# A change to a kernel

A Trainium2 kernel in raw Bass. Each change is traced through the code before it is run; then its result is given, and at the end why.

## The inputs

From the reference program:

~~~python
D_MODEL = 1024
BATCH = 1
SEQ = 256
DEPTH = 2
N_A = DEPTH // 2
N_B = DEPTH - N_A
D_FF = 2816
D_RNN = 1280
N_GATE_BLOCKS = 5
GATE_BW = D_RNN // N_GATE_BLOCKS
CONV_WIDTH = 4
LRU_C = 8.0
N_HEADS = 16
HEAD_DIM = D_MODEL // N_HEADS
DILATION_PAIRS = ((128, 1), (512, 4), (2048, 16))
N_GROUPS = len(DILATION_PAIRS)
DEEPNORM_ALPHA = float((2 * DEPTH) ** 0.25)
DEEPNORM_BETA = float((8 * DEPTH) ** -0.25)
LN_EPS = 1e-5
NEG_INF = -1e30
N_META = 16
CHUNK = 128
PAD = (-N_META) % CHUNK
RET_HEADS = 4
RET_DK = 48
RET_DV = 96
RET_QK = RET_HEADS * RET_DK
RET_W = RET_HEADS * RET_DV
POOL_WINDOWS = (2, 4, 8, 16)
POOL_GROUP = 64
POOL_W = len(POOL_WINDOWS) * POOL_GROUP
FOX_HEADS = 6
FOX_DH = 64
FOX_W = FOX_HEADS * FOX_DH
D_MIX = RET_W + POOL_W + FOX_W
IN_SPLITS = (RET_QK, RET_QK, RET_W, RET_W, POOL_W, FOX_W, FOX_W, FOX_W, FOX_HEADS)
D_IN = sum(IN_SPLITS)
D_FF_2 = -(-8 * D_MODEL // (3 * 256)) * 256
ROPE_BASE = 10000.0
NEG_INF_2 = -1e30
def setup_inputs(seed=0):
    out = dict(first_inputs(seed))
    for name, value in second_inputs(seed + 1).items():
        if name != "x":
            out[name + "_2"] = value
    return out
def setup_inputs(seed=0):
    import zlib
    import numpy as np
    out = dict(_drawn_inputs(seed))
    spreads = {}
    factors = {'rg_conv_b': 5.294,
     'rg_gate_b': 8.0,
     'ln_emb_g_2': 5.212,
     'ln_emb_b_2': 5.05,
     'ret_gn_g_2': 8.0,
     'ln1_g_2': 3.87,
     'ln1_b_2': 3.765,
     'ln2_g_2': 4.111,
     'ln2_b_2': 3.903}
    for name, (base, spread) in spreads.items():
        noise = np.random.default_rng([zlib.crc32(name.encode()), seed]).standard_normal(out[name].shape)
        drawn = base * np.exp(spread * noise) if base else spread * noise
        out[name] = __import__('jax').numpy.asarray(drawn.astype(out[name].dtype))
    for name, factor in factors.items():
        out[name] = (out[name] * factor).astype(out[name].dtype)
    return out
~~~

## The kernel

This version passes the check below. Parts that the changes do not touch are left out, as marked.

~~~python
import numpy as np
import concourse.bass as bass
from concourse import mybir
P = 128
D = 1024
KD = D // P
SEQ = 256
META = 16
TOK = SEQ + META
FF = 2816
KF = FF // P
HALF_F = KF // 2
RNN = 1280
KR = RNN // P
# ... lines 15 to 20 stand in the diff
GROUPS = 3
PAIRS = HEADS // 2
HD = 64
DILATIONS = ((128, 1), (512, 4), (2048, 16))
SCORES = P + SEQ
RET_HEADS, RET_DK, RET_DV = 4, 48, 96
HALF_DK = RET_DK // 2
POOL_WINDOWS = (2, 4, 8, 16)
POOL_PAD = max(POOL_WINDOWS)
FOX_HEADS, FOX_W = 6, 384
LOGIT_ROW = RET_DV
LAYERS_2 = 2
# ... lines 33 to 38 stand in the diff
QT_AT = (0, 112, 208)
KEY_COLS = tuple(TOK - a for a in QT_AT)
KEY_AT = (0, TOK, TOK + KEY_COLS[1])
KEYS_ALL = sum(KEY_COLS)
FOX_COLS = tuple(a + n for a, n in zip(QT_AT, QT))
# ... lines 44 to 51 left out
C_CB = C_CW + CONV * KR
C_GB = C_CB + KR
# ... lines 54 to 68 left out
class Stage:
    def __init__(self, name, chunks, tiles, units):
        self.name, self.chunks, self.tiles, self.units = name, chunks, tiles, units
        self.cols = tiles * P
        self.n0 = self.u0 = 0
# ... lines 74 to 82 left out
    for st in s:
        st.n0, st.u0 = n, u
# ... lines 85 to 90 left out
def build(nc, x_in, meta_in, par_in, con_in, bias_in, con2_in, poolw_in, weights, out):
    fp32, fp32r = mybir.dt.float32, mybir.dt.float32r
    ALU, ACT = mybir.AluOpType, mybir.ActivationFunctionType
    AX = mybir.AxisListType
# ... lines 95 to 106 left out
    raw = [place(f"raw{i}", [CHUNK]) for i in range(SLOTS)]
    whi = [place(f"whi{i}", [CHUNK], fp32r) for i in range(SLOTS)]
    wlo = [place(f"wlo{i}", [CHUNK], fp32r) for i in range(SLOTS)]
# ... lines 110 to 115 left out
    sq = place("sq", [KD, TOK])
# ... lines 117 to 125 left out
    sums = place("sums", [2, TOK])
# ... lines 127 to 132 left out
    sgate = place("sgate", [2, TOK])
# ... lines 134 to 145 left out
    qT = place("qT", [2, GROUPS, SEQ])
# ... lines 147 to 187 left out
    psum = nc.psum_tensor("psum", [P, 8, 512], fp32)
    ps = psum.__enter__()
    sems = []
    def sem(name):
        s = nc.semaphore(name)
        sems.append(s)
        return s.__enter__()
# ... lines 195 to 200 left out
    raw_landed = [sem(f"raw_landed{i}") for i in range(SLOTS)]
    w_hi_done = sem("w_hi_done")
    w_lo_done = sem("w_lo_done")
    chunk_used = sem("chunk_used")
# ... lines 205 to 208 left out
    gate_done = sem("gate_done")
    h_hi_done = sem("h_hi_done")
    h_ready = sem("h_ready")
    mean_done = sem("mean_done")
    shift_done = sem("shift_done")
# ... lines 214 to 219 stand in the diff
    sq_done = sem("sq_done")
    var_ready = sem("var_ready")
    std_done = sem("std_done")
    rstd_done = sem("rstd_done")
    spread = sem("spread")
# ... lines 225 to 258 left out
    fx_done = sem("fx_done")
# ... lines 260 to 285 left out
    def steps(eng, count, body, start=0, done=0):
# ... lines 287 to 295 left out
        for s in range(SLOTS * full, count):
            body(s // SLOTS, s % SLOTS)
    def at(st, i, j):
        return SLOTS * i + (st.n0 + j), (st.n0 + j) % SLOTS, i + (st.n0 + j) // SLOTS
    def ahead(st, i, j):
        cols = st.cols
        if isinstance(i, int) and SLOTS * i + j + AHEAD >= st.chunks:
            if st.next is None:
                return None
            cols = st.next.cols
        return *at(st, i, j + AHEAD), cols
    norms = [("out0", SEQ, "x"), ("rg_out", SEQ, "x"), ("out1", SEQ, "x"), ("out2", SEQ, "x"),
             ("o", SEQ, "x"), ("out3", SEQ, "y"), ("emb", TOK, "x"), ("mixo0", TOK, "x"),
             ("out4", TOK, "x"), ("mixo1", SEQ, "x"), ("out5", SEQ, "y")]
    norm_no = {name: n for n, (name, _, _) in enumerate(norms)}
    version, versions = {"start": 0}, 1
    for name, _, kind in norms:
        if kind == "x":
# ... lines 314 to 317 left out
    now = "start"
    for st in stages:
        x_of[st.name] = version[now]
        if st.name in norm_no:
            now = st.name if st.name in version else "emb"
# ... lines 323 to 328 stand in the diff
    h_base = [KF * f for f in range(6)]
    @block.sync
    def _(sp):
        def load(st, i, j, first=False):
            n, slot, _ = at(st, i, j)
            if not first:
                sp.wait_ge(w_lo_done, n - SLOTS + 1)
            sp.dma_start(raw[slot][:, 0:st.cols], weights[st.name][SLOTS * i + j]).then_inc(raw_landed[slot], 16)
        for st in stages:
            start = 0
            if st.n0 == 0:
# ... lines 340 to 360 left out
            full = st.chunks // SLOTS
# ... lines 362 to 367 left out
            for s in range(SLOTS * full, st.chunks):
# ... lines 369 to 374 left out
    def _(pe):
        def products(slot, tile, hi, lo, bank, T, start, stop, rows=P):
            w = slice(tile * P, (tile + 1) * P)
            nc.tensor.matmul(acc(bank, T), whi[slot][0:rows, w], hi, start=start, stop=False)
            nc.tensor.matmul(acc(bank, T), whi[slot][0:rows, w], lo, start=False, stop=False)
            return nc.tensor.matmul(acc(bank, T), wlo[slot][0:rows, w], hi, start=False, stop=stop)
        def x_tile(k, T):
            return x_hi[:, k, tok0(T):TOK], x_lo[:, k, tok0(T):TOK]
        def from_x(st, i, j, bank, behind, arriving=False):
            T = tokens[st.name]
            n, slot, _ = at(st, i, j)
            pe.wait_ge(acc_free, behind)
            pe.wait_ge(w_lo_done, n + 1)
            for k in range(KD):
                if arriving:
# ... lines 390 to 413 stand in the diff
            first = isinstance(i, int) and i == 0
            todo = [k for k in range(tiles) if not (begun and first and j < 2 and k in begun)]
            if len(todo) == tiles:
                pe.wait_ge(acc_free, SLOTS * i + (st.u0 + j - 3))
                pe.wait_ge(w_lo_done, at(st, i, j)[0] + 1)
# ... lines 419 to 422 left out
            last.then_inc(chunk_used, 1)
            shift(st, i, j)
        def h_products(st, i, j, k, start, stop):
            T = tokens[st.name]
# ... lines 427 to 429 left out
        def begin(st, j, k):
            if k == 0:
                pe.wait_ge(acc_free, st.u0)
                pe.wait_ge(w_lo_done, st.n0 + j + 1)
            h_products(st, 0, j, k, k == 0, False)
        def keep_warm(count):
            for _ in range(count):
                nc.tensor.matmul(acc(7, SEQ), h_hi[:, 0, 0:P], h_hi[:, 0, 0:SEQ], start=True, stop=True)
        def shift(st, i, j):
            if isinstance(i, int) and i == 0 and j == (2 if st.chunks == 2 * KD else 1):
                T = tokens[st.name]
                pe.wait_ge(inputs_in, 32)
                pe.wait_ge(acc_free, st.u0 + 1)
                nc.tensor.matmul(acc(7, T), ones_d, r[:, 0, tok0(T):TOK], start=True, stop=True).then_inc(shift_done, 1)
        def ffn(f):
            st = by_name[f"in{f}"]
            all_from_x(st, lambda i, j: 2 * i + (st.u0 + j // 2 - 1))
            so = by_name[f"out{f}"]
            T = tokens[so.name]
            def half(i, j):
                n, slot, _ = at(so, i, j)
                if j % 2 == 0:
                    pe.wait_ge(acc_free, 2 * i + (so.u0 + j // 2 - 1))
                pe.wait_ge(w_lo_done, n + 1)
                for t in range(HALF_F):
# ... lines 455 to 457 left out
                    last = products(slot, t, h_hi[:, k, 0:T], h_lo[:, k, 0:T], j // 2, T, k == 0, k == KF - 1)
                last.then_inc(chunk_used, 1)
                shift(so, i, j)
            steps(pe, so.chunks, half, start=1)
        def layer_norm(name):
            n = norm_no[name]
            T = norms[n][1]
# ... lines 465 to 467 left out
            def means(tile, first=False, last=False):
                return nc.tensor.matmul(acc(4, T), ones_d, tile[:, t], start=first, stop=last)
            def token_means(tile, col, last=False):
                for m, c in enumerate(starts):
                    ins = nc.tensor.matmul(ps[:, 5, col + m:col + m + 1], tile[:, c:c + P], ones_d[:, 0:1],
                                           start=not started, stop=last and m == len(starts) - 1, skip_group_check=True)
                    started.append(1)
                return ins
            if name == "emb":
                pe.wait_ge(xc_done, 4 * n)
                for k in range(KD):
# ... lines 479 to 487 stand in the diff
                token_means(sums[:, 0, :], 0)
                token_means(sums[:, 1, :], 4)
                pe.wait_ge(acc_free, by_name[name].u0 + by_name[name].units)
                means(r[:, KD - 1, :], last=True).then_inc(mean_done, 1)
                token_means(r[:, KD - 1, :], 0)
                pe.wait_ge(sq_done, KD * (n + 1))
                ins = token_means(sq[:, KD - 1, :], 4, True)
            ins.then_inc(stat_done, 1)
            keep_warm(6)
            pe.wait_ge(rstd_done, n + 1)
            for m, c in enumerate(starts):
                ins = nc.tensor.matmul(ps[:, 6, c - starts[0]:c - starts[0] + P], rstd_t[:, m:m + 1].broadcast_to([P, P]),
                                       ident, start=True, stop=True)
            ins.then_inc(spread, 1)
            keep_warm(12)
# ... lines 503 to 511 stand in the diff
                    c = dense.index(s)
                    from_x(st, i, j, c % 4, st.u0 + (dense[c - 4] + 1 if c >= 4 else 0))
                    continue
                n, slot, _ = at(st, i, j)
                pe.wait_ge(w_lo_done, n + 1)
                if b:
                    pe.wait_ge(acc_free, st.u0 + RG_ORDER.index(("gate", b - 1)) + 1)
                pe.wait_ge(u_ready, 2 * b + 2)
                for m in range(4):
                    for k in range(2):
                        c = KR + 2 * b + k
                        last = products(slot, 2 * m + k, h_hi[:, c, 0:SEQ], h_lo[:, c, 0:SEQ], 4 + m, SEQ, k == 0, k == 1)
                last.then_inc(chunk_used, 1)
# ... lines 525 to 533 left out
            steps(pe, so.chunks, lambda i, j: from_h(so, i, j, KR, ready=ready, begun=early))
        def keys_values():
            st = by_name["kv"]
            all_from_x(st, lambda i, j: SLOTS * i + (st.u0 + j - 3))
            pe.wait_ge(acc_free, st.u0 + st.units)
            for t in range(2):
                for m in range(KD):
                    last = nc.tensor.transpose(ps[:, 4 + 2 * t + m // 4, (m % 4) * P:(m % 4 + 1) * P],
                                               sq[:, m, t * P:(t + 1) * P], ident)
            last.then_inc(vT_done, 1)
        def attention():
            st = by_name["q"]
            pe.wait_ge(acc_free, st.u0)
# ... lines 547 to 555 stand in the diff
                if a:
                    pe.wait_ge(biased, a)
                for g in range(GROUPS):
                    nc.tensor.matmul(ps[:, 2 + g, 0:P], qT[rows, hp % 2, g, 0:P], kT[rows, hp, 0:P], start=True, stop=True)
                    last = nc.tensor.matmul(ps[:, 2 + g, P:SCORES], qT[rows, hp % 2, g, P:SEQ], kT[rows, hp, :],
                                            start=True, stop=True)
                last.then_inc(scored, 1)
            def transposed(a):
# ... lines 564 to 566 left out
                for n in range(SCORES // P):
                    last = nc.tensor.transpose(ps[:, 5, n * P:(n + 1) * P], s_at[:, a % 2, 0, n * P:(n + 1) * P], ident)
                last.then_inc(pT_done, 1)
            def values(a):
                hp, e = a // 2, a % 2
                o = ps[HD * e:HD * (e + 1), 6 + hp % 2, :]
# ... lines 573 to 576 left out
                nc.tensor.matmul(o[:, 0:SEQ], v_tok[:, 0, col], pT[:, a % 2, 0:SEQ], start=True, stop=False)
                nc.tensor.matmul(o[:, P:SEQ], v_tok[:, 1, col], pT[:, a % 2, SEQ:SEQ + P],
                                 start=False, stop=True).then_inc(pv_done, 1)
            so, early = by_name["o"], range(PAIRS - 2)
            for hp in range(PAIRS + 2):
                a, b, behind = 2 * hp - 2, 2 * hp - 1, 2 * hp - 3
# ... lines 583 to 592 left out
                if hp >= 2:
                    transposed(behind)
# ... lines 595 to 599 left out
                if hp >= 2:
                    values(behind)
# ... lines 602 to 610 left out
            steps(pe, so.chunks, lambda i, j: from_h(so, i, j, KD, ready=lambda k: pe.wait_ge(at_ready, k + 1), begun=early))
        def hybrid(l):
            st = by_name[f"mix{l}"]
            pe.wait_ge(acc_free, st.u0)
            pe.wait_ge(con2_landed, 16 * (SLOTS + 1))
# ... lines 616 to 624 stand in the diff
            def fox_scores(h):
                rows = slice(HD * (h % 2), HD * (h % 2 + 1))
                if h == 0:
                    pe.wait_ge(c_done, l + 1)
                    pe.wait_ge(acc_free, st.u0 + FOX0 + 6)
# ... lines 630 to 635 left out
                for q, (bank, c) in enumerate(((b, 0), (b, FOX_AT[1]), (b + 1, 0))):
                    n = FOX_COLS[q]
                    o = ps[0:QT[q], bank, c:c + n]
# ... lines 639 to 642 left out
            def fox_transposed(h):
# ... lines 644 to 646 left out
                for k in range(3):
                    for q in range(k, 3):
                        to, c = KEY_AT[k] + QT_AT[q] - QT_AT[k], FOX_AT[q] + QT_AT[k]
                        last = nc.tensor.transpose(ps[0:QT[k], 4, to:to + QT[q]], s_fox[0:QT[q], b, c:c + QT[k]],
# ... lines 651 to 709 left out
            for s in range(WIN_TILES):
                tile(s)
                n = s - GATE0
                if n == 0:
                    pe.wait_ge(acc_free, st.u0 + VR0 + 3)
# ... lines 715 to 735 left out
            for h in range(FOX_HEADS):
                if h + 1 < FOX_HEADS:
                    fox_scores(h + 1)
                if h == 0:
                    pe.wait_ge(acc_free, st.u0 + WIN_TILES)
# ... lines 741 to 754 left out
            steps(pe, so.chunks, lambda i, j: from_h(so, i, j, MIX_K, ready=ready, begun=early))
        pe.wait_ge(zeros, 1)
        for _ in range(8):
            nc.tensor.matmul(acc(7, SEQ), sums[:, 0, 0:P], sums[:, 0, 0:SEQ], start=True, stop=True)
# ... lines 759 to 771 left out
        layer_norm("emb")
# ... lines 773 to 776 left out
            layer_norm(f"out{4 + l}")
    @block.scalar
    def _(act):
        own = [0]
        def link(ins):
            own[0] += 1
            ins.then_inc(act_step, 1)
            act.wait_ge(act_step, own[0])
        def round_chunk(n, slot, rnd, cols):
            act.wait_ge(raw_landed[slot], 16 * rnd + 16)
            if not isinstance(n, int) or n >= SLOTS:
                act.wait_ge(chunk_used, n - SLOTS + 1)
            nc.scalar.activation(whi[slot][:, 0:cols], raw[slot][:, 0:cols], ACT.Copy).then_inc(w_hi_done, 1)
        def next_chunk(st, i, j):
            a = ahead(st, i, j)
            if a:
                round_chunk(*a)
        def round_ahead(st, i, j):
            if st.name in behind_norm and isinstance(i, int) and i == 0:
                if j >= 2:
                    next_chunk(st, i, j)
                n, t = last_norm
                for k in range((0, 0, 3, 6)[j], (0, 3, 6, KD)[j]):
                    nc.scalar.activation(ax[:, k, t], r[:, k, t], ACT.Identity, scale=ALPHA,
                                         bias=ab[:, KD * n + k:KD * n + k + 1]).then_inc(ax_done, 1)
            else:
                next_chunk(st, i, j)
        last_norm = []
        def before_norm(st):
            nc.scalar.activation(spare[:, :], eps[:, :], ACT.Sqrt)
            if st.next:
                round_chunk(*ahead(st.next, 0, 0))
        def start():
            round_chunk(0, 0, 0, stages[0].cols)
            for k in range(KD):
                act.wait_ge(x_landed[k // (KD // 2)], 16)
                nc.scalar.activation(x_hi[:, k, META:TOK], r[:, k, META:TOK], ACT.Copy).then_inc(x_hi_done, 1)
                if k == 1:
                    round_chunk(1, 1, 0, stages[0].cols)
            act.wait_ge(par_landed, 16)
            nc.scalar.activation(ab[:, :], par[:, C_B:C_B + N_LN * KD], ACT.Copy, scale=ALPHA)
            link(nc.scalar.activation(lser[:, 0, :], par[:, C_LAM:C_LAM + KR], ACT.Abs))
            nc.scalar.activation(lser[:, 1, :], lser[:, 0, :], ACT.Exp, scale=-1.0).then_inc(ser_e, 1)
        def first_ax(half):
            for k in range(KD // 2 * half, KD // 2 * (half + 1)):
                nc.scalar.activation(ax[:, k, META:TOK], r[:, k, META:TOK], ACT.Copy, scale=ALPHA).then_inc(ax_done, 1)
        def ffn(f):
            st = by_name[f"in{f}"]
            T = tokens[st.name]
            def step(i, j):
                round_ahead(st, i, j)
                if f == 0 and isinstance(i, int) and i and j % 2:
                    first_ax(j // 2)
                if j % 2 == 0:
                    p = 2 * i + j // 2
                    act.wait_ge(chunk_used, SLOTS * i + (st.n0 + j + 1))
                    act.wait_ge(acc_free, 2 * i + (st.u0 + j // 2 - 1))
                    nc.scalar.activation(sgate[:, j // 2, 0:T], acc(j, T), ACT.Silu).then_inc(gate_done, 1)
            steps(act, st.chunks, step, start=1)
            so = by_name[f"out{f}"]
            def out_step(i, j):
                round_ahead(so, i, j)
# ... lines 839 to 843 left out
        def square(st, i, j):
            T = tokens[st.name]
# ... lines 846 to 848 left out
            if isinstance(i, int) and i + j == 1:
                act.wait_ge(shifted, norm_stages.index(st.name) + 1)
                nc.scalar.activation(sq[:, 0, t], r[:, 0, t], ACT.Square).then_inc(sq_done, 1)
            act.wait_ge(acc_free, i + (st.u0 + j + 1))
            nc.scalar.activation(sq[:, i + j, t], r[:, i + j, t], ACT.Square).then_inc(sq_done, 1)
# ... lines 854 to 863 left out
        def layer_norm(name):
            n = norm_no[name]
            _, T, kind = norms[n]
            t = slice(tok0(T), TOK)
            nt = len(token_starts(T))
            if name == "emb":
                for k in range(KD):
                    act.wait_ge(xc_done, 4 * n + k // 2 + 1)
                    nc.scalar.activation(sq[:, k, :], r[:, k, :], ACT.Square).then_inc(sq_done, 1)
            act.wait_ge(stat_done, n + 1)
            if name == "emb":
                nc.scalar.activation(std_t[:, 0:nt], ps[:, 5, 4:4 + nt], ACT.Sqrt, bias=eps[:, 0:1]).then_inc(std_done, 1)
            else:
                ns = norm_stages.index(name)
                nc.scalar.activation(msq[:, 0:nt], ps[:, 5, 0:nt], ACT.Square).then_inc(msq_done, 1)
                act.wait_ge(var_ready, ns + 1)
                nc.scalar.activation(std_t[:, 0:nt], var_t[:, 0:nt], ACT.Sqrt, bias=eps[:, 0:1]).then_inc(std_done, 1)
# ... lines 881 to 884 left out
            for k in range(KD):
                act.wait_ge(xn_done, KD * n + k + 1)
                if kind == "x":
                    nc.scalar.activation(x_hi[:, k, t], r[:, k, t], ACT.Identity, bias=b(k)).then_inc(x_hi_done, 1)
                else:
                    nc.scalar.activation(r[:, k, t], r[:, k, t], ACT.Identity, bias=b(k)).then_inc(y_done, 1)
            last_norm[:] = n, t
        def recurrent():
            st = by_name["rg"]
            col = lambda c, k: par[:, c + k:c + k + 1]
            def round_u(m):
                act.wait_ge(conv_done, m + 1)
                nc.scalar.activation(h_hi[:, KR + m, 0:SEQ], uc[:, m, :], ACT.Copy).then_inc(u_hi_done, 1)
# ... lines 898 to 911 left out
            def gelu(part):
                first, end = H_PARTS[part]
                act.wait_ge(acc_free, st.u0 + RG_ORDER.index(("y", end - 1)) + 1)
                nc.scalar.activation(ybr[:, first:end, :], ybr[:, first:end, :], ACT.Gelu_apprx_tanh).then_inc(gelu_done, 1)
            def round_result(part):
                first, end = H_PARTS[part]
                act.wait_ge(rg_prod, part + 1)
# ... lines 919 to 925 stand in the diff
                    round_u(KR - 1)
                if s and RG_ORDER[s - 1][0] == "gate":
                    b = RG_ORDER[s - 1][1]
                    act.wait_ge(spc_done, 1)
                    act.wait_ge(acc_free, st.u0 + s)
                    tanh(2 * b)
                    tanh(2 * b + 1)
                if kind == "y":
# ... lines 934 to 944 left out
                act.wait_ge(chunk_used, st.n0 + s + 1)
                if kind == "u":
                    bank = acc((m % 4), SEQ)
                    if m >= 2:
                        act.wait_ge(conv_done, m - 1)
                    nc.scalar.activation(upad[:, m % 2, CONV - 1:], bank, ACT.Copy).then_inc(u_raw, 1)
                    nc.scalar.activation(uc[:, m, :], bank, ACT.Identity, scale=col(C_CW, (CONV - 1) * KR + m),
                                         bias=col(C_CB, m)).then_inc(acc_free, 1)
                elif kind == "gate":
                    for d in range(2):
                        nc.scalar.activation(dec[:, 2 * m + d, :], acc(4 + d, SEQ), ACT.Sigmoid, bias=col(C_GB, 2 * m + d))
                    for d in range(2):
                        last = nc.scalar.activation(ybr[:, 2 * m + d, :], acc(6 + d, SEQ), ACT.Sigmoid,
                                                    bias=col(C_GB, KR + 2 * m + d))
                    last.then_inc(acc_free, 1)
                else:
                    act.wait_ge(iu_done, m // 2 + 1)
                    nc.scalar.activation(ybr[:, m, :], acc((KR + m) % 4, SEQ), ACT.Copy).then_inc(acc_free, 1)
# ... lines 963 to 966 left out
        def keys_values():
            st = by_name["kv"]
            for s in range(2 * KD):
                round_ahead(st, s // SLOTS, s % SLOTS)
                act.wait_ge(chunk_used, st.n0 + s + 1)
                dst = kT[:, s, :] if s < KD else sq[:, s - KD, 0:SEQ]
                nc.scalar.activation(dst, acc(s % SLOTS, SEQ), ACT.Copy).then_inc(acc_free, 1)
            act.wait_ge(vT_done, 1)
            for t in range(2):
                for half in range(2):
                    nc.scalar.activation(v_tok[:, t, 512 * half:512 * half + 512], ps[:, 4 + 2 * t + half, :],
                                         ACT.Copy).then_inc(v_copied, 1)
        def attention():
            st = by_name["q"]
            def query(s):
                round_ahead(st, s // SLOTS, s % SLOTS)
                act.wait_ge(chunk_used, st.n0 + s + 1)
# ... lines 984 to 990 stand in the diff
                b = a % 2
                nc.scalar.activation(s_at[:, b, :, 0:P], s_at[:, b, :, 0:P], ACT.Exp,
                                     bias=nmax[:, b, 0:1], accum_out=den[:, b, 0:1])
                nc.scalar.activation(s_at[:, b, :, P:], s_at[:, b, :, P:], ACT.Exp,
                                     bias=nmax[:, b, 1:2], accum_out=den[:, b, 1:2]).then_inc(probs, 1)
            def copy_transposed(a):
# ... lines 997 to 999 left out
                nc.scalar.activation(pT[:, a % 2, :], ps[:, 5, 0:SCORES], ACT.Copy).then_inc(pT_copied, 1)
            def round_output(hp):
                act.wait_ge(pv_done, 2 * hp + 2)
                nc.scalar.activation(h_hi[:, hp, 0:SEQ], acc(6 + hp % 2, SEQ), ACT.Copy).then_inc(at_hi, 1)
            for hp in range(PAIRS + 2):
                a, b, behind = 2 * hp - 2, 2 * hp - 1, 2 * hp - 3
# ... lines 1006 to 1009 left out
                if hp >= 2:
                    copy_transposed(behind)
# ... lines 1012 to 1018 left out
                    query(3 * hp + 2)
                if 1 <= hp <= PAIRS:
                    exps(b)
            squares(by_name["o"])
        def hybrid(l):
            st = by_name[f"mix{l}"]
# ... lines 1025 to 1031 stand in the diff
                elif s < GATE0:
                    dst, scale = vr[:, s - VR0, :], 1.0
# ... lines 1034 to 1041 stand in the diff
                    if s == POOL0:
                        act.wait_ge(up_zero, l + 1)
                    dst, scale = up[:, s - POOL0, POOL_PAD:], 1.0
                elif s < FOX0 + 3:
                    dst, scale = qf[:, s - FOX0, :], float(HD) ** -0.5
# ... lines 1047 to 1050 left out
                nc.scalar.activation(dst, src, ACT.Copy, scale=scale).then_inc(acc_free, 1)
            def exps(h):
                act.wait_ge(nmax_done, HEADS + f0 + h + 1)
                b = h % 2
                for q, (c, n, m) in enumerate(zip(FOX_AT, FOX_COLS, QT)):
                    last = nc.scalar.activation(s_fox[0:m, b, c:c + n], s_fox[0:m, b, c:c + n], ACT.Exp,
                                                bias=nmax_f[0:m, b, q:q + 1], accum_out=den_f[0:m, b, q:q + 1])
                last.then_inc(probs, 1)
            def copy_transposed(h):
# ... lines 1060 to 1062 left out
                for k in range(3):
                    c = slice(KEY_AT[k], KEY_AT[k] + KEY_COLS[k])
                    last = nc.scalar.activation(pT_fox[0:QT[k], h % 2, c], ps[0:QT[k], 4, c], ACT.Copy)
                last.then_inc(pT_copied, 1)
            def round_output(hp):
                act.wait_ge(pv_done, HEADS + f0 + 2 * hp + 2)
                nc.scalar.activation(h_hi[:, RET_HEADS + 2 + hp, :], acc(5, TOK), ACT.Copy).then_inc(at_hi, 1)
            def copy_values(n, dst, banks):
                cols = FOX_W
                act.wait_ge(vt2_done, 2 * l + n + 1)
                for t in range(3):
                    last = nc.scalar.activation(dst[0:QT[t], t, 0:cols], ps[0:QT[t], banks[t], 0:cols], ACT.Copy)
# ... lines 1075 to 1077 left out
            for s in range(WIN_TILES):
# ... lines 1079 to 1083 left out
                if 3 <= n < 3 + RET_HEADS:
                    h = n - 3
                    act.wait_ge(ret_o, RET_HEADS * l + h + 1)
                    nc.scalar.activation(osb[hd, h, :], ps[hd, out_bank[h], 0:TOK], ACT.Copy).then_inc(ret_osb, 1)
# ... lines 1088 to 1093 left out
                if n == 6:
                    act.wait_ge(acc_free, st.u0 + POOL0)
                    nc.scalar.activation(gsb[:, :, :], gsb[:, :, :], ACT.Silu).then_inc(silu2, 1)
                if n == 9:
                    act.wait_ge(ret_var, RET_HEADS * (l + 1))
                    nc.scalar.activation(std4[0:RET_HEADS, :], ps[0:RET_HEADS, 2, 0:TOK], ACT.Sqrt,
                                         bias=eps[0:RET_HEADS, 0:1]).then_inc(ret_std, 1)
# ... lines 1101 to 1136 left out
    def _(dve):
        own = [0]
        def link(ins):
            own[0] += 1
            ins.then_inc(dve_step, 1)
            dve.wait_ge(dve_step, own[0])
        V = nc.vector
        f = lambda ap: ap.bitcast(fp32)
        def rest_of_chunk(n, slot, rnd, cols):
            dve.wait_ge(w_hi_done, n + 1)
            V.tensor_tensor(wlo[slot][:, 0:cols], raw[slot][:, 0:cols], f(whi[slot][:, 0:cols]),
                            ALU.subtract).then_inc(w_lo_done, 1)
        def rest_ahead(st, i, j):
            if st.name in behind_norm and isinstance(i, int) and i + j == 0:
                return
            a = ahead(st, i, j)
            if a:
                rest_of_chunk(*a)
# ... lines 1155 to 1165 left out
        def start():
            V.memset(sums[:, :, :], 0.0).then_inc(zeros, 1)
            link(V.memset(eps[:, :], LN_EPS))
            dve.sem_inc(acc_free, SLOTS)
            rest_of_chunk(0, 0, 0, stages[0].cols)
            for k in range(KD):
                dve.wait_ge(x_hi_done, k + 1)
                V.tensor_tensor(x_lo[:, k, META:TOK], r[:, k, META:TOK], f(x_hi[:, k, META:TOK]),
                                ALU.subtract).then_inc(x_ready, 1)
# ... lines 1175 to 1187 left out
        def ffn(fn):
            st = by_name[f"in{fn}"]
            T = tokens[st.name]
            h0 = h_base[fn]
            def step(i, j):
# ... lines 1193 to 1195 left out
                if j % 2:
                    b = j // 2
                    p = 2 * i + b
                    dve.wait_ge(chunk_used, SLOTS * i + (st.n0 + j + 1))
                    dve.wait_ge(gate_done, 2 * i + (KF * fn + b + 1))
                    V.tensor_tensor(prod[:, b, 0:T], sgate[:, b, 0:T], acc(j, T), ALU.mult).then_inc(acc_free, 1)
                    dve.wait_ge(acc_free, 2 * i + (st.u0 + b + 1))
                    V.tensor_copy(h_hi[:, p, 0:T], prod[:, b, 0:T]).then_inc(h_hi_done, 1)
                    dve.wait_ge(h_hi_done, 2 * i + (h0 + b + 1))
                    V.tensor_tensor(h_lo[:, p, 0:T], prod[:, b, 0:T], f(h_hi[:, p, 0:T]),
                                    ALU.subtract).then_inc(h_ready, 1)
# ... lines 1207 to 1217 left out
        def add_tile(st, i, j, bank, chunks_used, scale):
            T = tokens[st.name]
# ... lines 1220 to 1223 left out
            def less_shift(tile, signal):
                return V.scalar_tensor_tensor(tile, acc(7, T), float(-KD), tile, ALU.mult, ALU.add).then_inc(signal, 1)
            def add_square(late):
                dve.wait_ge(sq_done, i + (KD * norm_no[st.name] + j - late + 1))
                return V.tensor_tensor(sums[:, 1, t], sums[:, 1, t], sq[:, i + (j - late), t], ALU.add)
            if isinstance(i, int) and m == 1:
# ... lines 1230 to 1232 left out
                V.tensor_tensor(sums[:, 0, t], sums[:, 0, t], r[:, 0, t], ALU.add)
# ... lines 1234 to 1236 left out
            if last:
                link(add_square(2))
# ... lines 1239 to 1241 left out
            if last and st.next:
                rest_of_chunk(*ahead(st.next, 0, 0))
            dve.wait_ge(chunk_used, chunks_used)
            V.scalar_tensor_tensor(r[:, m, t], acc(bank, T), scale, ax[:, m, t], ALU.mult, ALU.add).then_inc(acc_free, 1)
            if not first and not last:
                dve.wait_ge(acc_free, i + (st.u0 + j + 1))
                V.tensor_tensor(sums[:, 0, t], sums[:, 0, t], r[:, m, t], ALU.add)
        def add_to_ax(st):
            new_sums(st)
            def step(i, j):
                rest_ahead(st, i, j)
                add_tile(st, SLOTS * i, j, j, SLOTS * i + (st.n0 + j + 1), 1.0)
            steps(dve, st.chunks, step)
        def layer_norm(name):
            n = norm_no[name]
            _, T, kind = norms[n]
            t = slice(tok0(T), TOK)
            nt = len(token_starts(T))
# ... lines 1260 to 1269 stand in the diff
                dve.wait_ge(msq_done, ns + 1)
                V.tensor_tensor(var_t[:, 0:nt], ps[:, 5, 4:4 + nt], msq[:, 0:nt], ALU.subtract).then_inc(var_ready, 1)
            dve.wait_ge(std_done, n + 1)
            V.reciprocal(rstd_t[:, 0:nt], std_t[:, 0:nt]).then_inc(rstd_done, 1)
            if name != "emb":
# ... lines 1275 to 1279 left out
            for k in range(KD + 1):
                if k == 2 and name != "emb":
# ... lines 1282 to 1284 left out
                if k < KD:
                    V.scalar_tensor_tensor(r[:, k, t], r[:, k, t], par[:, C_G + KD * n + k:C_G + KD * n + k + 1],
                                           acc(6, T), ALU.mult, ALU.mult).then_inc(xn_done, 1)
                if k and kind == "x":
                    c = C_B + KD * n + k - 1
                    dve.wait_ge(x_hi_done, KD * v + k)
                    V.scalar_tensor_tensor(x_lo[:, k - 1, t], r[:, k - 1, t], par[:, c:c + 1], f(x_hi[:, k - 1, t]),
                                           ALU.add, ALU.subtract).then_inc(x_ready, 1)
        def recurrent():
            st = by_name["rg"]
            V.memset(upad[:, :, 0:CONV - 1], 0.0).then_inc(pad_zero, 1)
            def rest_of_u(m):
                dve.wait_ge(u_hi_done, m + 1)
                V.tensor_tensor(h_lo[:, KR + m, 0:SEQ], uc[:, m, :], f(h_hi[:, KR + m, 0:SEQ]), ALU.subtract).then_inc(u_ready, 1)
            def convolve(m):
                dve.wait_ge(u_raw, m + 1)
                dve.wait_ge(acc_free, st.u0 + RG_ORDER.index(("u", m)) + 1)
                for j in range(CONV - 1):
                    ins = V.scalar_tensor_tensor(uc[:, m, :], upad[:, m % 2, j:j + SEQ],
                                                 par[:, C_CW + j * KR + m:C_CW + j * KR + m + 1], uc[:, m, :], ALU.mult, ALU.add)
                    if j < CONV - 2:
                        link(ins)
                ins.then_inc(conv_done, 1)
            def gate_input(b):
                dve.wait_ge(acc_free, st.u0 + RG_ORDER.index(("gate", b)) + 1)
                c = slice(2 * b, 2 * b + 2)
                V.tensor_tensor(uc[:, c, :], uc[:, c, :], ybr[:, c, :], ALU.mult).then_inc(iu_done, 1)
            def root_argument(half):
                c = slice(5 * half, 5 * half + 5)
                dve.wait_ge(a2_done, half + 1)
                V.scalar_tensor_tensor(tnh[:, c, :], a2[:, :, :], 1.0, tnh[:, c, :], ALU.add, ALU.mult).then_inc(v_arg, 1)
            def scan(half):
                c = slice(5 * half, 5 * half + 5)
                dve.wait_ge(v_root, half + 1)
                link(V.tensor_tensor(uc[:, c, :], uc[:, c, :], tnh[:, c, :], ALU.mult))
                for m in range(5 * half, 5 * half + 5):
                    V.tensor_tensor_scan(tnh[:, m, :], dec[:, m, :], uc[:, m, :], 0.0, ALU.mult, ALU.add).then_inc(dve_step, 1)
# ... lines 1322 to 1325 left out
                dve.wait_ge(gelu_done, part + 1)
                V.tensor_tensor(dec[:, c, :], tnh[:, c, :], ybr[:, c, :], ALU.mult).then_inc(rg_prod, 1)
            def rest_of_result(part):
                first, end = H_PARTS[part]
                dve.wait_ge(rg_hi, part + 1)
# ... lines 1331 to 1337 stand in the diff
                    if m:
                        rest_of_u(m - 1)
                    convolve(m)
                elif (kind, m) == ("gate", 3):
                    rest_of_u(KR - 1)
                if kind == "y":
# ... lines 1344 to 1358 left out
        def keys_values():
            st = by_name["kv"]
            steps(dve, st.chunks, lambda i, j: rest_ahead(st, i, j), start=1)
        def attention():
            st = by_name["q"]
            def rest(s):
                rest_ahead(st, s // SLOTS, s % SLOTS)
            def bias_max(a):
# ... lines 1367 to 1371 left out
                V.scalar_tensor_tensor(s_at[:, b, :, :], dist[:, :, :], slope, ps[:, 2:2 + GROUPS, 0:SCORES],
                                       ALU.mult, ALU.add).then_inc(biased, 1)
# ... lines 1374 to 1385 left out
            def rest_of_output(hp):
                dve.wait_ge(at_hi, hp + 1)
                V.tensor_tensor(h_lo[:, hp, 0:SEQ], acc(6 + hp % 2, SEQ), f(h_hi[:, hp, 0:SEQ]), ALU.subtract).then_inc(at_ready, 1)
            dve.wait_ge(bias_landed, 16)
            for hp in range(PAIRS + 2):
                a, b, behind = 2 * hp - 2, 2 * hp - 1, 2 * hp - 3
# ... lines 1392 to 1407 left out
        def hybrid(l):
            st = by_name[f"mix{l}"]
            f0 = FOX_HEADS * l
            lr = slice(LOGIT_ROW, LOGIT_ROW + FOX_HEADS)
# ... lines 1412 to 1414 left out
            def cumulative_logits(part):
# ... lines 1416 to 1424 left out
                V.tensor_tensor_scan(frow[lr, 1, :], con2[lr, B_ONE:B_ONE + TOK], s, 0.0, ALU.mult, ALU.add).then_inc(c_done, 1)
            def mask_max(h):
# ... lines 1427 to 1432 left out
                for q, at in enumerate(((bank, 0), (bank, FOX_AT[1]), (bank + 1, 0))):
                    c, n, m = FOX_AT[q], FOX_COLS[q], QT[q]
                    ins = V.tensor_tensor(s_fox[0:m, b, c:c + n], ps[0:m, at[0], at[1]:at[1] + n],
                                          con2[0:m, B_MASK + c:B_MASK + c + n], ALU.add)
                ins.then_inc(biased, 1)
                dve.wait_ge(biased, n_all + 1)
                for q, (c, n, m) in enumerate(zip(FOX_AT, FOX_COLS, QT)):
                    ins = V.tensor_reduce(nmax_f[0:m, b, q:q + 1], s_fox[0:m, b, c:c + n], AX.X, ALU.max, negate=True)
                ins.then_inc(nmax_done, 1)
            def normalise(h):
                b = h % 2
                dve.wait_ge(probs, HEADS + f0 + h + 1)
                for q in range(3):
                    ins = V.reciprocal(rden_f[0:QT[q], b, q:q + 1], den_f[0:QT[q], b, q:q + 1])
                link(ins)
                for q, (c, n, m) in enumerate(zip(FOX_AT, FOX_COLS, QT)):
                    s = s_fox[0:m, b, c:c + n]
                    ins = V.tensor_scalar(s, s, rden_f[0:m, b, q:q + 1], None, ALU.mult)
                ins.then_inc(probs_ready, 1)
            def rest_of_output(hp):
                dve.wait_ge(at_hi, PAIRS + 3 * l + hp + 1)
                k = RET_HEADS + 2 + hp
                V.tensor_tensor(h_lo[:, k, :], acc(5, TOK), f(h_hi[:, k, :]), ALU.subtract).then_inc(at_ready, 1)
            def rotate(which):
                x1, x2 = rot_in[:, 2 * which, :], rot_in[:, 2 * which + 1, :]
                cos, sin = k2(B_COS, TOK), k2(B_SIN, TOK)
                dve.wait_ge(acc_free, st.u0 + ROT0 + 2 * which + 2)
                for half, (p, q, op) in enumerate(((cos, sin, ALU.subtract), (sin, cos, ALU.add))):
                    V.tensor_tensor(rtmp[:, 0, :], x1, p, ALU.mult)
                    link(V.tensor_tensor(rtmp[:, 1, :], x2, q, ALU.mult))
                    ins = V.tensor_tensor(rot[:, 2 * which + half, :], rtmp[:, 0, :], rtmp[:, 1, :], op)
                    ins.then_inc(rot_done, 1)
                    dve.wait_ge(rot_done, 4 * l + 2 * which + half + 1)
            def pool(part):
                dve.wait_ge(acc_free, st.u0 + FOX0)
# ... lines 1468 to 1470 left out
                if part == 1:
                    cnt = con2[:, B_CNT:B_CNT + 2 * TOK].rearrange("p (m t) -> p m t", m=2)
                    link(V.tensor_tensor(w_b[:, :, tok], w_b[:, :, tok], cnt, ALU.mult))
                    V.tensor_tensor(w_b[:, :, tok], w_b[:, :, tok], up[:, :, tok], ALU.subtract).then_inc(pool_done, 1)
# ... lines 1475 to 1484 left out
            def decay(h):
# ... lines 1486 to 1490 left out
                for k in range(3):
                    at = slice(KEY_AT[k], KEY_AT[k] + KEY_COLS[k])
                    ins = V.tensor_tensor(s_fox[0:QT[k], h % 2, at], ps[0:QT[k], 2 + h % 2, at],
                                          k2(c, KEYS_ALL)[0:QT[k], at], ALU.mult)
                ins.then_inc(ret_d, 1)
            out_bank = (4, 5, 6, 7)
            hd = slice(0, RET_DV)
            def centre(h):
                dve.wait_ge(ret_mean, RET_HEADS * l + h + 1)
                V.tensor_tensor(osb[hd, h, :], osb[hd, h, :], ps[hd, out_bank[h], 0:TOK], ALU.subtract).then_inc(ret_xc, 1)
            def gated(h):
# ... lines 1502 to 1509 left out
                V.tensor_tensor(h_lo[hd, h, :], osb[hd, h, :], f(h_hi[hd, h, :]), ALU.subtract).then_inc(ret_ready, 1)
            for s in range(WIN_TILES):
# ... lines 1512 to 1529 left out
                if n == 12:
                    for m in range(2):
                        dve.wait_ge(pool_hi, 2 * l + m + 1)
                        V.scalar_tensor_tensor(h_lo[:, RET_HEADS + m, :], acc(2 + m, TOK),
                                               par[:, C_PS + 2 * l + m:C_PS + 2 * l + m + 1], f(h_hi[:, RET_HEADS + m, :]),
                                               ALU.mult, ALU.subtract).then_inc(pool_ready, 1)
# ... lines 1536 to 1569 left out
def constants():
# ... lines 1571 to 1577 left out
    bias = np.full((P, GROUPS, SCORES), far, np.float32)
# ... lines 1579 to 1611 left out
def chunks(w, halves=1):
# ... lines 1613 to 1639 left out
def kernel(**inputs):
# ... lines 1641 to 1684 left out
    con, bias, con2 = constants()
# ... lines 1686 to 1696 left out
~~~

## The check

Each version is built for the chip and then run in the instruction-level simulator with its race detector on. The run must end, and the outputs must be finite and agree with the reference within bounds. A version can fail by a data race, a semaphore race, a deadlock, NaN or inf, wrong values, a read of memory that it has not written, or a refusal by the build. The simulator fills memory that was never written with NaN and refuses most reads of bytes that still belong to an earlier tile.

## Change 1, to the kernel above

~~~diff
--- before.py
+++ after.py
@@ -15,6 +15,7 @@
 GATE_BLOCKS = 5
 RG_ORDER = ([("u", 0), ("u", 1)] + [x for b in range(4) for x in (("u", 2 * b + 2), ("u", 2 * b + 3), ("gate", b))]
             + [("y", 0), ("gate", 4)] + [("y", m) for m in range(1, KR)])
+RG_VECTOR = [("y", m) for m in range(1, 6)]
 H_PARTS = ((0, 5), (5, 8), (8, 10))
 CONV = 4
 HEADS = 16
@@ -33,6 +34,7 @@
 ALPHA = float(4.0 ** 0.25)
 LN_EPS = 1e-5
 SLOTS = 4
+FIRST = 3
 AHEAD = 2
 CHUNK = HALF_F * P
 QT = (112, 96, 64)
@@ -214,6 +216,7 @@
     shifted = sem("shifted")
     ax_shifted = sem("ax_shifted")
     xc_done = sem("xc_done")
+    emb_squares = sem("emb_squares")
     sums_done = sem("sums_done")
     stat_done = sem("stat_done")
     msq_done = sem("msq_done")
@@ -323,6 +326,7 @@
     tokens = {st.name: SEQ if st.n0 < by_name["mix0"].n0 or st.n0 > by_name["mix1"].n0 else TOK for st in stages}
     h_at = lambda st: META if st.name == "mixo1" else 0
     token_starts = lambda T: [tok0(T) + min(t * P, T - P) for t in range(-(-T // P))]
+    two_banks = lambda s: 2 if s == 2 else s % 2
     norm_stages = [x[0] for x in norms if x[0] != "emb"]
     behind_norm = {a.next.name for a in stages if a.name in norm_no and a.next}
     acc = lambda bank, T: ps[:, bank, 0:T]
@@ -390,24 +394,23 @@
                     pe.wait_ge(x_ready, k + 1)
                 last = products(slot, k, *x_tile(k, T), bank, T, k == 0, k == KD - 1)
             last.then_inc(chunk_used, 1)
-        def first_two(st):
+        def first_chunks(st):
             T = tokens[st.name]
-            for j in range(2):
-                pe.wait_ge(w_lo_done, st.n0 + j + 1)
+            pe.wait_ge(w_lo_done, st.n0 + FIRST)
             for k in range(KD):
                 pe.wait_ge(x_ready, KD * x_of[st.name] + k + 1)
-                for j in range(2):
+                for j in range(FIRST):
                     last = products((st.n0 + j) % SLOTS, k, *x_tile(k, T), j, T, k == 0, k == KD - 1)
                     if k == KD - 1:
                         last.then_inc(chunk_used, 1)
         def all_from_x(st, behind):
             pe.wait_ge(acc_free, st.u0)
             if st.n0:
-                first_two(st)
+                first_chunks(st)
             else:
-                for j in range(2):
+                for j in range(FIRST):
                     from_x(st, 0, j, j, st.u0, arriving=True)
-            for j in range(2, SLOTS):
+            for j in range(FIRST, SLOTS):
                 from_x(st, 0, j, j, behind(0, j))
             steps(pe, st.chunks, lambda i, j: from_x(st, i, j, j, behind(i, j)), start=1, done=1)
         def from_h(st, i, j, tiles, ready=None, begun=None):
@@ -479,9 +482,8 @@
                     pe.wait_ge(y_done, k + 1)
                     ins = means(r[:, k, :], k == 0, k == KD - 1)
                 ins.then_inc(mean_done, 1)
-                for k in range(KD):
-                    pe.wait_ge(sq_done, KD * n + k + 1)
-                    ins = token_means(sq[:, k, :], 4, k == KD - 1)
+                pe.wait_ge(emb_squares, KD)
+                ins = token_means(sums[:, 1, :], 4, True)
             else:
                 pe.wait_ge(sums_done, norm_stages.index(name) + 1)
                 means(sums[:, 0, :], first=True)
@@ -503,9 +505,9 @@
         def recurrent():
             st, so = by_name["rg"], by_name["rg_out"]
             pe.wait_ge(acc_free, st.u0)
-            first_two(st)
+            first_chunks(st)
             dense = [s for s, (kind, _) in enumerate(RG_ORDER) if kind != "gate"]
-            for s in range(2, st.chunks):
+            for s in range(FIRST, st.chunks):
                 kind, b = RG_ORDER[s]
                 i, j = s // SLOTS, s % SLOTS
                 if kind != "gate":
@@ -547,9 +549,9 @@
             pe.wait_ge(v_copied, 4)
             def query(s):
                 if s == 0:
-                    first_two(st)
-                if s >= 2:
-                    from_x(st, s // SLOTS, s % SLOTS, s % 2, st.u0 + s - 1)
+                    first_chunks(st)
+                if s >= FIRST:
+                    from_x(st, s // SLOTS, s % SLOTS, two_banks(s), st.u0 + s - 1)
             def scores(a):
                 hp, rows = a // 2, slice(HD * (a % 2), HD * (a % 2 + 1))
                 pe.wait_ge(acc_free, st.u0 + GROUPS * (hp + 1))
@@ -616,9 +618,9 @@
             f0 = FOX_HEADS * l
             def tile(s):
                 if s == 0:
-                    first_two(st)
-                if s >= 2:
-                    from_x(st, s // SLOTS, s % SLOTS, s % 2, st.u0 + s - 1)
+                    first_chunks(st)
+                if s >= FIRST:
+                    from_x(st, s // SLOTS, s % SLOTS, two_banks(s), st.u0 + s - 1)
             def token_tiles(t):
                 return slice(QT_AT[t], QT_AT[t] + QT[t])
             score_bank = lambda h: 2 if h % 2 == 0 else 6
@@ -919,7 +921,10 @@
                 nc.scalar.activation(h_hi[:, first:end, 0:SEQ], dec[:, first:end, :], ACT.Copy).then_inc(rg_hi, 1)
             act.wait_ge(pad_zero, 1)
             for s, (kind, m) in enumerate(RG_ORDER):
-                round_ahead(st, s // SLOTS, s % SLOTS)
+                if (kind, m) in RG_VECTOR:
+                    act.sem_inc(w_hi_done, 1)
+                else:
+                    round_ahead(st, s // SLOTS, s % SLOTS)
                 if kind == "u" and m:
                     round_u(m - 1)
                 elif (kind, m) == ("gate", 3):
@@ -984,7 +989,7 @@
                 hp = s // GROUPS
                 if hp >= 2:
                     act.wait_ge(scored, 2 * hp - 2)
-                nc.scalar.activation(qT[:, hp % 2, s % GROUPS, :], acc(s % 2, SEQ), ACT.Copy,
+                nc.scalar.activation(qT[:, hp % 2, s % GROUPS, :], acc(two_banks(s), SEQ), ACT.Copy,
                                      scale=float(HD) ** -0.5).then_inc(acc_free, 1)
             def exps(a):
                 act.wait_ge(nmax_done, a + 1)
@@ -1025,7 +1030,7 @@
             f0 = FOX_HEADS * l
             lr = slice(LOGIT_ROW, LOGIT_ROW + FOX_HEADS)
             def tile(s):
-                src = acc(s % 2, TOK)
+                src = acc(two_banks(s), TOK)
                 act.wait_ge(chunk_used, st.n0 + s + 1)
                 if s < VR0:
                     dst, scale = rot_in[:, s - ROT0, :], 1.0
@@ -1034,8 +1039,8 @@
                 elif s < POOL0:
                     if s == GATE0:
                         bf = par[lr, C_BF + l:C_BF + l + 1]
-                        nc.scalar.activation(sgate[lr, 0, :], ps[lr, s % 2, 0:TOK], ACT.Identity, bias=bf).then_inc(fx_done, 1)
-                        link(nc.scalar.activation(sgate[lr, 1, :], ps[lr, s % 2, 0:TOK], ACT.Abs, bias=bf))
+                        nc.scalar.activation(sgate[lr, 0, :], ps[lr, two_banks(s), 0:TOK], ACT.Identity, bias=bf).then_inc(fx_done, 1)
+                        link(nc.scalar.activation(sgate[lr, 1, :], ps[lr, two_banks(s), 0:TOK], ACT.Abs, bias=bf))
                         nc.scalar.activation(sgate[lr, 1, :], sgate[lr, 1, :], ACT.Exp, scale=-1.0).then_inc(fe_done, 1)
                     dst, scale = gsb[:, s - GATE0, :], 1.0
                 elif s < FOX0:
@@ -1260,10 +1265,17 @@
             def centre(k):
                 mean = acc(4, T).unsqueeze(1).broadcast_to([P, 2, T])
                 V.tensor_tensor(r[:, k:k + 2, t], r[:, k:k + 2, t], mean, ALU.subtract).then_inc(xc_done, 1)
+            if name == "emb":
+                V.memset(sums[:, 1, :], 0.0)
             dve.wait_ge(mean_done, n + 1)
             if name == "emb":
                 for k in range(0, KD, 2):
                     centre(k)
+                for k in range(KD):
+                    dve.wait_ge(sq_done, KD * n + k + 1)
+                    if k:
+                        dve.wait_ge(emb_squares, k)
+                    V.tensor_tensor(sums[:, 1, :], sums[:, 1, :], sq[:, k, :], ALU.add).then_inc(emb_squares, 1)
             else:
                 centre(0)
                 ns = norm_stages.index(name)
@@ -1331,7 +1343,15 @@
                 V.tensor_tensor(h_lo[:, first:end, 0:SEQ], dec[:, first:end, :], f(h_hi[:, first:end, 0:SEQ]),
                                 ALU.subtract).then_inc(rg_ready, 1)
             for s, (kind, m) in enumerate(RG_ORDER):
-                rest_ahead(st, s // SLOTS, s % SLOTS)
+                if (kind, m) in RG_VECTOR:
+                    n, slot, rnd, cols = ahead(st, s // SLOTS, s % SLOTS)
+                    dve.wait_ge(raw_landed[slot], 16 * rnd + 16)
+                    dve.wait_ge(chunk_used, n - SLOTS + 1)
+                    link(V.tensor_copy(whi[slot][:, 0:cols], raw[slot][:, 0:cols]))
+                    V.tensor_tensor(wlo[slot][:, 0:cols], raw[slot][:, 0:cols], f(whi[slot][:, 0:cols]),
+                                    ALU.subtract).then_inc(w_lo_done, 1)
+                else:
+                    rest_ahead(st, s // SLOTS, s % SLOTS)
                 if s and RG_ORDER[s - 1][0] == "gate":
                     gate_input(RG_ORDER[s - 1][1])
                 if kind == "u":
~~~

### Trace

1. Hunks in order.
 - `RG_VECTOR`: names y1..y5.
 - `FIRST = 3`; new semaphore `emb_squares`; `two_banks(s)` gives 0,1,2,1,0,1,...
 - PE `first_chunks` fills banks 0..2 from three slots and waits `w_lo_done` n0+3; `all_from_x` follows it.
 - PE emb norm: eight `sq` reductions become one over `sums[:, 1, :]`.
 - PE rg, q, mix: start at s=3, q and mix with banks from `two_banks`.
 - ACT rg: `act.sem_inc(w_hi_done, 1)` replaces five roundings.
 - ACT q and mix: read `two_banks(s)`.
 - DVE emb norm: memset and eight adds into `sums[:, 1, :]`.
 - DVE rg: five chunks rounded by `V.tensor_copy` into `whi`.

2. Does `two_banks` reuse a bank too early? s=0,1,2 go to banks 0,1,2. s=3 goes to bank 1 and waits `st.u0 + s - 1` = u0+2, so s=1 is evacuated. s=4 goes to bank 0 with u0+3, and s=0 left at u0+1. s=5 goes to bank 1 with u0+4, when s=3 is out. From there parity repeats. ACT reads the same function at every printed reader, both `ps[lr, two_banks(s), 0:TOK]` lines included.

3. Is bank 2 free at those moments? In q, `scores` writes banks 2..4 after `acc_free` u0+3 at hp=0, which is the evacuation of s=2. Before q, in2 used banks 0..3 and out2 banks 0 and 1, and `pe.wait_ge(acc_free, st.u0)` covers their reads; the norm's matmuls use 4..7. In mix, the printed window work starts at n = s-GATE0 = 0 behind `st.u0 + VR0 + 3`, later than s=2. Some window lines are left out. In rg, s=2 is dense index 2, bank 2, as before. In the ffn stages `behind(0,2)` was 2·0+u0+1-1 = u0, the wait `all_from_x` already makes; for kv it was u0-1. No bank is shared while open.

4. Can `pe.wait_ge(w_lo_done, st.n0 + FIRST)` deadlock with `AHEAD = 2`? Chunk 2 must be prepared before anyone waits on chunk 0's use. Behind a norm, `before_norm` issues `round_chunk(*ahead(st.next, 0, 0))`, which is chunk 2, and DVE's `rest_of_chunk(*ahead(st.next, 0, 0))` runs in the last `add_tile`. in2 follows kv without a norm: ACT's step j=0 calls `round_ahead` first and only then waits `chunk_used`. For in2, chunk 2's slot needs `chunk_used` n0-1, which kv supplies. DVE's step in ffn likewise calls `rest_ahead` first, which depends on nothing of in2. Stage 0 takes the `from_x` path: chunk 2 waits `w_lo_done` 3, and ACT's step j=0 rounds it before its `chunk_used` wait. The waits unwind.

5. Interleaving three accumulations at k=0..7: each bank has its own `start=k==0`, and the Trainium skill's PSUM page makes the flag's clearing local to one bank. The third chunk's slot is (n0+2)%4, distinct from the other two. ACT reads bank 0 after its own increment while PE finishes banks 1 and 2, which are different banks, so no collision.

6. Emb statistics. `V.memset(sums[:, 1, :], 0.0)` precedes `mean_done`. Might PE still read `sums` for out3? DVE has passed out3's `std_done`, which came through `var_ready`, `msq_done`, `stat_done`; so those reads ended. First add: it waits `sq_done` 8·6+1 = 49; ACT's square for k=0 waited `xc_done` 25, incremented by `centre(0)`, later than the memset on the same in-order engine. So the zero has landed. k=1 waits `emb_squares` 1, k=7 waits 7, PE waits 8. Every read-after-write is fenced.

7. `token_means(sums[:, 1, :], 4, True)`: three starts for TOK=272. The first matmul carries `start=not started`, the others land on cleared columns and overwrite; columns 4..6 match `ps[:, 5, 4:4 + nt]`. Summing eight tiles and then taking means equals the old accumulation. ACT rewrites `sq` only after `stat_done`, which now lies behind DVE's adds. The values agree.

8. DVE rounding in rg. y1..y5 are s=16..20, so chunks n0+18..n0+22; `ahead` returns four items and never None, as 22 < 25. `raw_landed[slot]` at 16·rnd+16 covers the DMA; `chunk_used` n-3 covers PE's reads of `whi` and `wlo`. `link` completes the copy before the subtract reads it. `V.tensor_copy` to fp32r is the form of `V.tensor_copy(h_hi[...], prod[...])`, so the rounding is legal and `raw - whi` remains exact. The sync queue reloads `raw` after `w_lo_done`, and only DVE now reads those chunks. ACT's next rounding, chunk 23, waits `chunk_used` n0+20, and PE used chunk 19 after `w_lo_done`, which orders the two `whi` writers.

9. Does DVE waiting on `chunk_used` stall the ring? At s=16 it needs n0+15 (y0), at s=17 n0+16 (gate 4), at s=20 n0+19 (y3). Gate 4 needs `u_ready` 10, from `rest_of_u(KR - 1)` at s=13. y3 is dense index 13 and needs `dense[9] + 1` = u0+13, an ACT evacuation already passed. ACT's y copies need `iu_done` 1 first, and `gate_input(4)` follows at s=16. ACT formerly made the same wait, so DVE inherited it. No cycle shows; the scan lines 1344-1358 are left out.

10. `act.sem_inc(w_hi_done, 1)` mixes a bare increment with engine increments. Could it fill a wait for a rounding not yet complete? DVE at s=15 waits n0+18 for chunk 17. The Trainium skill's PSUM page says a sequencer increment may fire when earlier engine instructions are merely dispatched. Between chunk 17's rounding and the s=16 increment stand `act.wait_ge(chunk_used, st.n0 + s + 1)` at s=15, for chunk 15, and four sigmoids. Printed lines do not tie chunk 15's use to chunk 17's rounding. On that reading, n0+18 may be met early. Lines 934-944 are left out.

11. How wide is the exposure? From s=17 the increments come after ACT's `acc_free` u0+16 wait at s=16, which the gate 4 sigmoids raise, behind chunk 17's rounding on a FIFO engine. At s=21 DVE waits n0+24, which needs all of n0+24 increments, chunk 23's included, so no substitution is possible. Only the first bare increment is loose. It comes from the same engine, in program order, after four further activations and a wait on PE; the early meeting needs the sequencer to run well ahead. It remains possible, not certain.

12. Weighing: banks, the three-chunk start, the emb sums and the DVE rounding all close. The riskiest access is DVE's read of `whi` for chunk n0+17, guarded by `w_hi_done` n0+18; if the bare increment counts in ACT's order it closes, otherwise a semaphore race is the first fault. Since both increments come from one in-order engine with several activations between, a pass is somewhat more likely, with C as the alternative.

Verdict before the run: it passes the check (chance of passing: 60 in 100).

### Result

The version failed with a semaphore race.

~~~text
SemaphoreRace: Activation (I-11257) increments semaphore 111:w_hi_done from 78 to 79 and is not ordered after DVE (I-13985)'s wait for it >= 77, which can be met by Activation (I-11241) (incremented it to 77) and also by this update: on hardware the wait may pass after either.
~~~

## Trying a fix

Step 10 names it: `act.sem_inc(w_hi_done, 1)` at s=16 takes 78 to 79, likely with n0 = 60. The DVE wait for 77 guards chunk n0+16, one before step 10's. Repair: only ACT roundings count; DVE's five are subtracted from its later waits.

~~~diff
--- before.py
+++ after.py
@@ -922,7 +922,5 @@
             act.wait_ge(pad_zero, 1)
             for s, (kind, m) in enumerate(RG_ORDER):
-                if (kind, m) in RG_VECTOR:
-                    act.sem_inc(w_hi_done, 1)
-                else:
+                if (kind, m) not in RG_VECTOR:
                     round_ahead(st, s // SLOTS, s % SLOTS)
                 if kind == "u" and m:
@@ -1148,6 +1146,7 @@
         V = nc.vector
         f = lambda ap: ap.bitcast(fp32)
+        vector_rounded = [0]
         def rest_of_chunk(n, slot, rnd, cols):
-            dve.wait_ge(w_hi_done, n + 1)
+            dve.wait_ge(w_hi_done, n - vector_rounded[0] + 1)
             V.tensor_tensor(wlo[slot][:, 0:cols], raw[slot][:, 0:cols], f(whi[slot][:, 0:cols]),
                             ALU.subtract).then_inc(w_lo_done, 1)
@@ -1349,4 +1348,5 @@
                     dve.wait_ge(chunk_used, n - SLOTS + 1)
                     link(V.tensor_copy(whi[slot][:, 0:cols], raw[slot][:, 0:cols]))
+                    vector_rounded[0] += 1
                     V.tensor_tensor(wlo[slot][:, 0:cols], raw[slot][:, 0:cols], f(whi[slot][:, 0:cols]),
                                     ALU.subtract).then_inc(w_lo_done, 1)
~~~

Every increment of `w_hi_done` printed now sits on an ACT rounding, in engine order, so an uncounted one follows those a wait counted. Chunk n0+23 is awaited at n0+19, which its own rounding supplies, and later chunks keep that offset of five. The new risk is a left-out wait on `w_hi_done` that still expects the old count, which would deadlock, or another fault hidden behind the first. Both look less likely than a pass. Chance of passing: 82 in 100.

The patched version passed the check.

The pass confirms that, with the increments left on roundings and `vector_rounded[0]` subtracted, the race is gone and the changed counts hang nothing; no chip ran the patched version. The patch cures the fault without added waits and gives nothing up: DVE still rounds its five chunks. The subtraction relies on `recurrent` being traced before the later chunks' waits.

## Why change 1 failed

The skill's PSUM page decides it: an increment attached to an engine instruction fires on completion, while a sequencer's increment may fire when earlier instructions are only dispatched. Before the change each increment rode on an `activation` of ACT's strictly FIFO queue. The bare `sem_inc` at s=16 is ordered after neither the rounding of chunk n0+16 nor DVE's wait for 77, so it can fill that wait in the rounding's place. By that rule a chip can be harmed too: `wlo` may be computed from a stale `whi`. No chip run shows it (not run).

The trace in hindsight. Steps 10 and 11 reached the fault, and step 10 found no printed wait that orders the two increments: "Printed lines do not tie chunk 15's use to chunk 17's rounding". Step 11 then counted the activations between as distance, and step 12 discounted the race: "Since both increments come from one in-order engine with several activations between, a pass is somewhat more likely". That contradicts step 10, because the engine's order does not hold back a sequencer's increment, intervening activations are no wait, and a race needs only the possibility.

Step 10 tested only DVE's wait for n0+18. The wait in the message, for chunk n0+16, is left open by the same argument, because ACT's printed `chunk_used` waits before s=16 reach only chunk n0+15.

To carry over. When a bare `sem_inc` shares a semaphore with an engine's completion increments, check, for each wait that does not count it, that something orders it after the engine increments the waiter counts, or after that waiter's wait. For a bare increment, program order on the same engine, even with several activations between, does not do so.
